# A change to a kernel

A Trainium2 kernel in Tile. Each change is traced through the code before it is run; then its result is given, and at the end why.

## The inputs

From the reference program:

~~~python
D_MODEL = 1024
BATCH = 1
SEQ = 512
DEPTH = 2
DEC_BATCH = 8
DEC_SEQ = 8
PAST_LEN = 4096
PAGE_SIZE = 128
N_MIXERS = 2
N_A = (DEPTH + 1) // 2
N_B = DEPTH // 2
A_WIDTH = 2 * D_MODEL
A_CONV = 3
B_WIDTH = 2 * D_MODEL
B_CONV = 4
B_HEADS = 4
B_DK = B_WIDTH // B_HEADS
B_DV = B_WIDTH // B_HEADS
B_CHUNK = 64
RMS_EPS = 1e-6
LN_EPS = 1e-5
kernel_name = "hybrid_shortconv_mlstm_step"
_drawn_inputs = setup_inputs
def setup_inputs(seed: int = 0) -> dict:
    key = jax.random.key(seed)
    ks = jax.random.split(key, 24)
    f32 = jnp.float32
    def nrm(k, shape, scale):
        return jax.random.normal(k, shape, f32) * scale
    ig_bias = nrm(ks[19], (N_B, B_HEADS), 0.1)
    fg_bias = jnp.linspace(3.0, 6.0, B_HEADS, dtype=f32)[None, :] + nrm(ks[20], (N_B, B_HEADS), 0.01)
    return {
        'x_prompt': nrm(ks[0], (BATCH, SEQ, D_MODEL), 1.0),
        'x_sample': nrm(ks[1], (DEC_BATCH, DEC_SEQ, D_MODEL), 1.0),
        'state_conv_a': nrm(ks[2], (N_A, DEC_BATCH, A_CONV - 1, A_WIDTH), 1.0),
        'state_conv_b': nrm(ks[3], (N_B, DEC_BATCH, B_CONV - 1, B_WIDTH), 1.0),
        'state_C': nrm(ks[4], (N_B, DEC_BATCH, B_HEADS, B_DK, B_DV), B_DK ** -0.5),
        'state_n': nrm(ks[5], (N_B, DEC_BATCH, B_HEADS, B_DK), B_DK ** -0.5),
        'state_m': nrm(ks[6], (N_B, DEC_BATCH, B_HEADS), 1.0),
        'norm_w': 1.0 + nrm(ks[7], (DEPTH, D_MODEL), 0.02),
        'final_norm_w': 1.0 + nrm(ks[8], (D_MODEL,), 0.02),
        'a_w_in': nrm(ks[9], (N_A, D_MODEL, 4 * A_WIDTH), D_MODEL ** -0.5),
        'a_conv_w': nrm(ks[10], (N_A, A_CONV, A_WIDTH), A_CONV ** -0.5),
        'a_w_out': nrm(ks[11], (N_A, A_WIDTH, D_MODEL), A_WIDTH ** -0.5),
        'b_w_in': nrm(ks[12], (N_B, D_MODEL, 2 * B_WIDTH), D_MODEL ** -0.5),
        'b_conv_w': nrm(ks[13], (N_B, B_CONV, B_WIDTH), B_CONV ** -0.5),
        'b_conv_b': nrm(ks[14], (N_B, B_WIDTH), 0.02),
        'b_w_q': nrm(ks[15], (N_B, B_WIDTH, B_HEADS * B_DK), B_WIDTH ** -0.5),
        'b_w_k': nrm(ks[16], (N_B, B_WIDTH, B_HEADS * B_DK), B_WIDTH ** -0.5),
        'b_w_v': nrm(ks[17], (N_B, B_WIDTH, B_HEADS * B_DV), B_WIDTH ** -0.5),
        'b_w_if': nrm(ks[18], (N_B, 3 * B_WIDTH, 2 * B_HEADS), (3 * B_WIDTH) ** -0.5),
        'b_b_if': jnp.concatenate([ig_bias, fg_bias], axis=-1),
        'b_skip': 1.0 + nrm(ks[21], (N_B, B_WIDTH), 0.02),
        'b_onorm_w': 1.0 + nrm(ks[22], (N_B, B_WIDTH), 0.02),
        'b_w_out': nrm(ks[23], (N_B, B_WIDTH, D_MODEL), B_WIDTH ** -0.5),
    }
def setup_inputs(seed=0):
    import zlib
    import numpy as np
    out = dict(_drawn_inputs(seed))
    spreads = {}
    factors = {}
    for name, (base, spread) in spreads.items():
        noise = np.random.default_rng([zlib.crc32(name.encode()), seed]).standard_normal(out[name].shape)
        drawn = base * np.exp(spread * noise) if base else spread * noise
        out[name] = __import__('jax').numpy.asarray(drawn.astype(out[name].dtype))
    for name, factor in factors.items():
        out[name] = (out[name] * factor).astype(out[name].dtype)
    return out
~~~

## The kernel

This version passes the check below. Parts that the changes do not touch are left out, as marked.

~~~python
from collections import deque
from contextlib import ExitStack, nullcontext
import numpy as np
import concourse.bass as bass
from concourse import mybir
F32 = mybir.dt.float32
F32R = mybir.dt.float32r
BF16 = mybir.dt.bfloat16
AF = mybir.ActivationFunctionType
ALU = mybir.AluOpType
PSUM = bass.MemoryType.PSUM
DRAM = bass.MemoryType.DRAM
P = 128
D = 1024
W = 2048
KD = D // P
NW = W // P
NH = 4
NP = 512
NS = 64
NT = NP + NS
# ... lines 22 to 29 left out
    COLS[_name] = _n
    _n += _cnt
NCOL = _n
CST = {}
_n = 0
for _name, _cnt in (("ident", 128), ("ones", 128), ("causal", 128), ("smask", 256), ("sel", 64),
                    ("seln", 4), ("gmask", 4), ("k_low", 1), ("v_low", 1), ("v_one", 2)):
# ... lines 37 to 43 stand in the diff
H0 = 4
H1 = 2
WARM2 = 14
LAG = 6
AHEAD = 2
FH = 2
SECOND = tuple(range(3, 14, 2))
# ... lines 51 to 56 left out
def trunk(tc, io):
    nc = tc.nc
    ctx = ExitStack()
    with ctx:
        act = ctx.enter_context(tc.tile_pool(name="act", bufs=N_SLOT))
        wpool = ctx.enter_context(tc.tile_pool(name="wpool", bufs=2))
        const = ctx.enter_context(tc.tile_pool(name="const", bufs=1))
        small = ctx.enter_context(tc.tile_pool(name="small", bufs=2))
        accs = [None, None]
        bank_tag = ["b1"]
        def accumulators(name, blocks=None):
            for i in (1,) if blocks is None else (1, 0):
                if accs[i] is not None:
                    accs[i][0].close()
                    accs[i] = None
            for i in (0, 1) if blocks else (1,):
                stack = ctx.enter_context(ExitStack())
                accs[i] = stack, stack.enter_context(tc.tile_pool(name=f"{name}{i}", bufs=4, space=PSUM))
        loads = {}
        def load_buffers(tag, name, bufs=None):
            for t in ("C", "raw") if tag == "raw" else ("C",):
                if t in loads:
                    loads.pop(t)[0].close()
            stack = ctx.enter_context(ExitStack())
            loads[tag] = stack, stack.enter_context(tc.tile_pool(name=name, bufs=1)), bufs
        def load_tile(name, tag):
            uid[0] += 1
            return loads[tag][1].tile([P, 2, 512], F32, name=f"{name}{uid[0]}", tag=tag, bufs=loads[tag][2])
        dram = ctx.enter_context(tc.tile_pool(name="dram", bufs=1, space=DRAM))
        uid = [0]
        layer0 = [False]
        def X(n=NT, name="x"):
            if not layer0[0]:
                return T(n, name=name)
            uid[0] += 1
            return loads["C"][1].tile([P, n], F32, name=f"{name}{uid[0]}", tag="X", bufs=7)
        def T(n=NT, dt=F32, name="t"):
            uid[0] += 1
            SLOTS[f"{name}{uid[0]}"] = n
            return act.tile([P, n], dt, name=f"{name}{uid[0]}", tag="T")
        def R(n=NT, name="r"):
            return T(n, F32R, name)
        def mm(name="mm"):
            uid[0] += 1
            return accs[1][1].tile([P, 1024], F32, name=f"{name}{uid[0]}", tag="mm", bufs=2)
        def block(name="blk"):
            uid[0] += 1
            return accs[0][1].tile([P, 512], F32, name=f"{name}{uid[0]}", tag="blk", bufs=4)[:, 0:HT]
        def bank(name="b"):
            uid[0] += 1
            return accs[bank_tag[0] == "b1"][1].tile([P, 512], F32, name=f"{name}{uid[0]}", tag=bank_tag[0], bufs=4)
        def S(shape, dt=F32, name="s", bufs=2):
            uid[0] += 1
            return small.tile(shape, dt, name=f"{name}{uid[0]}", tag=name, bufs=bufs)
        def flat(acc, n=NT):
            return acc[:, 256:256 + n]
        load = nc.sync.dma_start
# ... lines 114 to 120 left out
        def c(name, a=0, b=None):
            o, n = CST[name]
            return cst[:, o + a:o + (n if b is None else b)]
        last_hi, last_act = [], [None]
        def split(src, scale=None, n=NT):
            hi, lo = R(n, "hi"), R(n, "lo")
            if scale is None:
                nc.scalar.copy(hi, src)
                nc.vector.tensor_tensor(lo, src, hi.bitcast(F32), ALU.subtract)
            else:
                last_hi[:] = [nc.scalar.activation(hi, src, AF.Copy, scale=scale).ins]
                nc.vector.scalar_tensor_tensor(lo, src, scale, hi.bitcast(F32), ALU.mult, ALU.subtract)
            return hi, lo
        latest = [None]
        def later_load(**kw):
            with tc.issue_after(latest[0]):
                load(**kw)
        work = deque()
        def run(n=1):
            for _ in range(min(n, len(work))):
                work.popleft()()
# ... lines 142 to 147 left out
        def tick(us):
            if clock[1] is not None:
# ... lines 150 to 155 left out
        def weight_tile():
            return load_tile("wr", "raw").rearrange("p a (k x) -> p (a k) x", x=P)
        def split_weights(raw, i, keep=False):
            if keep:
                hi, lo = [R(512, n).rearrange("p (k x) -> p k x", x=P) for n in ("kh", "kl")]
            else:
                uid[0] += 1
                hi = wpool.tile([P, 4, P], F32R, name=f"wh{uid[0]}", tag="hi", bufs=4)
                lo = wpool.tile([P, 4, P], F32R, name=f"wl{uid[0]}", tag="lo", bufs=4)
            last_act[0] = nc.scalar.copy(hi, raw[:, 4 * i:4 * i + 4, :]).ins
            nc.vector.tensor_tensor(lo, raw[:, 4 * i:4 * i + 4, :], hi.bitcast(F32), ALU.subtract)
            return hi, lo
        def raw_weights(chunk):
            raw = weight_tile()
            latest[0] = load(out=raw, in_=io["wts"][chunk]).ins
            return raw
        def weights(chunk, keep=False, raw=None):
            if raw is None:
                raw = raw_weights(chunk)
            return [split_weights(raw, i, keep) for i in range(2)]
        def step(acc, w, xs, k, first, last, parts=HALVES):
            hi, lo = w[k // 4]
            xh, xl = xs[k]
            for p, (a, x) in enumerate(((hi, xh), (hi, xl), (lo, xh))):
# ... lines 180 to 182 left out
        def products(acc, w, xs, first, last, pops=(), parts=HALVES, hook=None):
            fence = nullcontext
            for k in range(8):
                if hook and hook[0] == k:
                    ins = hook[1]()
                    fence = lambda: tc.issue_after(ins)
                with fence():
                    step(acc, w, xs, k, first, last, parts)
                if k in pops:
                    run()
                tick(0.735 if len(parts) == 2 else 0.36)
        def gemm(chunk0, nchunk, xs, pops=()):
            acc = mm("acc")
            for c_ in range(nchunk):
                products(acc, weights(chunk0 + c_), xs[8 * c_:8 * c_ + 8], c_ == 0, c_ == nchunk - 1, pops)
# ... lines 198 to 205 stand in the diff
        def mixed(xa, xb):
            a, b = T(name="fa"), T(name="fb")
            nc.vector.tensor_tensor(a[:, 0:HT], xa[:, 0:HT], xa[:, HT:NT], ALU.subtract)
            nc.vector.tensor_tensor(a[:, HT:NT], xb[:, HT:NT], a[:, 0:HT], ALU.add)
            nc.vector.tensor_tensor(b[:, 0:HT], xa[:, HT:NT], xb[:, HT:NT], ALU.subtract)
            nc.vector.tensor_tensor(b[:, HT:NT], xb[:, 0:HT], a[:, HT:NT], ALU.subtract)
            return split(a), split(b)
        def blocks_of(a, b, b11, xb):
            (ah, al), (bh, bl), (xh, xl) = a, b, xb
            f, g = slice(0, HT), slice(HT, NT)
            return {"t1": (ah[:, f], al[:, f]), "t2": (ah[:, g], al[:, g]), "t3": (bh[:, f], bl[:, f]),
                    "t4": (bh[:, g], bl[:, g]), "b11": b11, "b21": (xh[:, f], xl[:, f]), "b22": (xh[:, g], xl[:, g])}
        def forms(xa, xb):
            a, b = mixed(xa, xb)
            o = R(name="hl")
            nc.scalar.copy(o[:, 0:HT], xa[:, 0:HT])
# ... lines 222 to 277 stand in the diff
                tt(p, p, m5, ALU.subtract)
                tt(o22, o22, p, ALU.add)
                tt(o12, o12, u, ALU.subtract)
                tt(o12, o12, bw, ALU.add)
                tt(o11, o11, bx, ALU.add)
                tt(o21, o21, by, ALU.add)
                return
            if xs is None:
                tt(o22, p, m5, ALU.subtract)
                nc.scalar.copy(o11, bx)
# ... lines 288 to 301 stand in the diff
            tt(o22, o22 if mid else bv, m5, ALU.subtract)
            for go in mid[3:]:
                go()
# ... lines 305 to 332 stand in the diff
            else:
                q = T(name="sq")
                nc.scalar.activation(q, x, AF.Square)
                eng.tensor_tensor(ssq, ssq, q, ALU.add)
        last_diag, last_sum = [], []
        def rms_columns(ssq, b, fast=False):
            n = ssq[0].shape[1] // b
            sums = bank("sums")[0:b, 0:n]
            for j, t in enumerate(ssq):
                for i in range(n):
                    last_sum[:] = [nc.tensor.matmul(sums[:, i:i + 1], t[:, b * i:b * i + b], c("ones", 0, 1), start=(i + j == 0),
                                                    stop=(i == n - 1 and j == len(ssq) - 1), skip_group_check=True).ins]
            m = S([P, 4], name="ms")[0:b, 0:n]
            nc.vector.tensor_scalar(m, sums, 1.0 / D, 1e-6, ALU.mult, ALU.add)
            r = S([P, 4], name="rs")[0:b, 0:n]
            if fast:
                nc.scalar.activation(r, sums, AF.Abs_reciprocal_sqrt, bias=col("eps")[0:b, :], scale=1.0 / D)
                t = S([P, 4], name="ts")[0:b, 0:n]
                nc.vector.scalar_tensor_tensor(t, r, -0.5, m, ALU.mult, ALU.mult)
                nc.vector.tensor_tensor(t, t, r, ALU.mult)
                nc.vector.scalar_tensor_tensor(r, t, 1.5, r, ALU.add, ALU.mult)
# ... lines 354 to 356 left out
        def rms_spread(r):
            b, n = r.shape
            diag = T(b * n, name="diag")[0:b, :].rearrange("p (i t) -> p i t", t=b)
            acc = bank("rms")[:, 0:b * n]
            for i in range(n):
                last_diag[:] = [nc.vector.tensor_scalar(diag[:, i, :], ident[0:b, 0:b], r[:, i:i + 1], None, ALU.mult).ins]
                last_sum[:] = [nc.tensor.matmul(acc[:, b * i:b * i + b], c("ones")[0:b, :], diag[:, i, :],
                                                start=True, stop=True).ins]
            return acc
        def conv_steps(cv, u, ext, taps):
            n = len(taps)
            h = n - 1
            cs = cv[:, NP:NT].rearrange("p (b t) -> p b t", t=8)
            def first():
                nc.scalar.activation(cv, u, AF.Copy, scale=taps[h])
                nc.vector.tensor_copy(ext[:, :, h:h + 8], u[:, NP:NT].rearrange("p (b t) -> p b t", t=8))
            def tap(s):
                nc.vector.scalar_tensor_tensor(cv[:, s:NP], u[:, 0:NP - s], taps[h - s], cv[:, s:NP],
                                               ALU.mult, ALU.add)
                nc.vector.scalar_tensor_tensor(cs, ext[:, :, h - s:h - s + 8], taps[h - s], cs, ALU.mult, ALU.add)
# ... lines 377 to 380 left out
        load(out=cols, in_=io["cols"])
# ... lines 382 to 385 left out
        def warm_up(n):
            b = bank("warm")
            for _ in range(n):
                ins = nc.tensor.matmul(b[:, 0:256], warm[:, 0:128], warm, start=True, stop=True).ins
            return ins
        accumulators("acc0", False)
        load_buffers("raw", "raw0", 4)
        load_buffers("C", "scratch0")
        layer0[0] = True
        warm_up(WARM)
        nc.scalar.preload_act_table_set("silu_and_others")
        xs, h1, w01 = [], [], [[], []]
        raw01 = [weight_tile() for _ in range(2)]
        for k in range(KD):
            x = T(name="x")
            latest[0] = load(out=x, in_=io["xT"][k]).ins
            xs.append(x)
            if k in (0, 3):
                for c_ in range(2):
                    i = 4 * (k // 3)
                    latest[0] = load(out=raw01[c_][:, i:i + 4, :], in_=io["wts"][c_][:, i:i + 4, :]).ins
        acc01 = [mm("acc") for _ in range(2)]
        for k in range(KD):
            h1.append(split(xs[k], col("norm0", k)))
# ... lines 410 to 428 left out
        fs = []
        def first_blocks(j):
            for x, i in ((xs[2 * j], 2 * j), (xs[2 * j + 1], 2 * j + 1)):
                nc.vector.tensor_scalar(x, x, col("norm0", i), None, ALU.mult)
            b11 = [x[:, 0:HT] for x in h1[2 * j]]
            fs.append(blocks_of(*mixed(xs[2 * j], xs[2 * j + 1]), b11, h1[2 * j + 1]))
        raw_product(acc01[0])
        with tc.issue_after(raw_product(acc01[1])):
            w3 = weights(3)
            for k in range(NSQ, KD):
                sumsq(ssq, xs[k], False)
# ... lines 440 to 444 left out
        for i in range(2):
            nc.scalar.copy(rb[:, 288 * i:288 * i + 288], rms_spread(rc[i]))
# ... lines 447 to 449 left out
        cpa = const.tile([P, NW, 2], F32, name="cpa")
# ... lines 451 to 453 left out
        for f in range(NW):
            if f % 4 == 0:
                ext = T(320, name="ext")
                load(out=ext, in_=io["exa"][f // 4])
            ext_f = ext[:, 80 * (f % 4):80 * (f % 4) + 80].rearrange("p (b t) -> p b t", t=10)
            u, cv = T(name="u"), T(name="cv")
            def gated(u=u, c_=cx[0], x=cx[1]):
                nc.vector.tensor_tensor(c_, c_, rb2, ALU.mult)
                nc.vector.tensor_tensor(u, x, c_, ALU.mult)
# ... lines 463 to 465 left out
            work.append(gated)
            work.extend(conv_steps(cv, u, ext_f, [col("ca0", f), col("ca1", f), col("ca2", f)]))
            work.append(saved)
            second = f in SECOND
            if second:
                block_weights(4 * f + 2, 4 * f + 3)
            zb = [raw_weights(4 * f + i) for i in (2, 3)] if f and not second else None
            if f + 1 < NW:
                cx = [T(name="cx") if f < 11 else X(name="cx") for _ in range(2)]
            if f == 0:
                for i in range(2):
                    acc = mm("acc")
                    products(acc, weights(4 + i), h1, True, True)
                    nc.scalar.copy(cx[i], flat(acc))
                    if i:
                        block_weights(8, 9)
# ... lines 482 to 484 left out
                mark(h1[0][0][:, 0:P], h1[0][0][:, 0:HT])
            elif f + 1 < NW:
                block_pair(4 * f + 4, 4 * f + 5, fs, None, *cx, False, pops=1)
            run(len(work))
            if 0 < f < NW - 2:
                block_weights(4 * f + 8, 4 * f + 9)
            def product(i):
                if f == 0:
                    return raws[i]
                acc = mm("acc")
                products(acc, weights(4 * f + i, raw=zb[i - 2]), h1, True, True)
                return flat(acc)
            z = T(name="z")
            if second:
                b_ = T(name="b")
                block_pair(4 * f + 2, 4 * f + 3, fs, None, z, b_, False)
                za = z
            else:
                za = product(2)
            nc.vector.tensor_tensor(z, za, rb, ALU.mult)
            nc.scalar.activation(z, z, AF.Silu)
            nc.vector.tensor_tensor(cv, b_ if second else product(3), cv, ALU.mult)
            nc.vector.tensor_tensor(cv, cv, z, ALU.mult)
            ya.append(split(cv))
            if f % 4 == 3:
                store(out=io["exa_out"][f // 4], in_=ext)
        load_buffers("C", "states1", 4)
        layer0[0] = False
        store(out=io["cpa_out"], in_=cpa)
        x1s = dram.tile([KD, P, NT], F32, name="x1s")
        ssq = T(name="ssq")
        h2 = []
        for m in range(KD):
            acc = gemm(64 + 2 * m, 2, ya)
            x = T(name="x")
            load(out=x, in_=io["xT"][m])
            nc.vector.tensor_tensor(x, flat(acc), x, ALU.add)
            store(out=x1s[m], in_=x)
            h2.append(split(x, col("norm1", m)))
            sumsq(ssq, x, m == 0)
        cpb = const.tile([P, NW, 3], F32, name="cpb")
        xcs = dram.tile([NW, P, NT], F32, name="xcs")
        xm, fm, us = [], [], []
        raws = []
        for f in range(2):
            acc = gemm(80 + f, 1, h2)
            raws.append(T(name="xm"))
            nc.scalar.copy(raws[f], flat(acc))
# ... lines 533 to 535 left out
        for i in range(2):
            nc.scalar.copy(rb[:, 288 * i:288 * i + 288], rms_spread(rc[i]))
        for f in range(NW):
            if f % 4 == 0:
                ext = T(352, name="ext")
                load(out=ext, in_=io["exb"][f // 4])
# ... lines 542 to 545 left out
            else:
                acc = gemm(80 + f, 1, h2)
                u = T(name="xm")
                if f < NW - 2:
                    nc.vector.tensor_tensor(u, flat(acc), rb, ALU.mult)
                else:
                    nc.scalar.copy(u, flat(acc))
                    nc.vector.tensor_tensor(u, u, rb, ALU.mult)
            us.append(u)
            if f >= 8:
                xm.append(split(u))
# ... lines 557 to 559 left out
            def begin(f=f, u=u, ext_f=ext_f, cv=cv):
                cv.append(T(name="xc"))
                cv.extend(conv_steps(cv[0], u, ext_f, [col(f"cb{j}", f) for j in range(4)]))
                cv[1]()
            def end(f=f, u=u, ext=ext, cv=cv):
# ... lines 565 to 567 left out
                if f % 4 == 3:
                    store(out=io["exb_out"][f // 4], in_=ext)
                if f == NW - 1:
                    store(out=io["cpb_out"], in_=cpb)
            slow.extend([begin] + [lambda s=s, cv=cv: cv[s]() for s in (2, 3, 4)] + [end])
            if f >= LAG:
                for _ in range(5):
                    drip()
            if f == NW - 3:
                block_weights(96, 98)
        gacc = T(name="gacc")
        def gates(group, tiles):
            w = S([P, P], name="wif")
            later_load(out=w, in_=io["wif"][group])
            for a, b, _ in HALVES:
# ... lines 583 to 586 left out
                if (a, group) == (0, 0) or (b, group) == (NT, 0):
                    nc.vector.tensor_copy(gacc[:, a:b], g[:, 0:b - a])
                else:
                    nc.vector.tensor_tensor(gacc[:, a:b], g[:, 0:b - a], gacc[:, a:b], ALU.add)
# ... lines 591 to 607 left out
        vps = [dram.tile([P, 4, 512], F32, name=f"vps{h}") for h in range(NH)]
        kps = [dram.tile([4, P, 512], F32, name=f"kps{h}") for h in range(NH)]
        vss = [dram.tile([P, 2, 512], F32, name=f"vss{h}") for h in range(NH)]
        kss = [dram.tile([P, 2, 512], F32, name=f"kss{h}") for h in range(NH)]
        xc, fc = [], []
        accumulators("acc1")
        bank_tag[0] = "b1"
        mark(xm[0][0][:, 0:P], xm[0][0][:, 0:HT])
        def later_tile(f):
            x = T(name="x")
            later_load(out=x, in_=xcs[f])
            return x
        def mixed_blocks(j):
            fc.append(forms(later_tile(2 * j), later_tile(2 * j + 1)))
        for h in range(NH):
            vt = []
            for dt in (0, 2):
# ... lines 625 to 643 stand in the diff
                st["qn"] = S([P, P], name="qn", bufs=3)
                nc.gpsimd.memset(st["qn"], 0.0)
            t = S([P, 64], name="qm")
            v = [a.rearrange("p (u g t) -> p u g t", u=2, t=8) for a in (q[:, NP:NT], t)]
            o = st["qn"].rearrange("p (g x) -> p g x", x=32)
            nc.gpsimd.tensor_tensor(v[1], v[0], nst[:, st["h"], :, dt, :].unsqueeze(3).broadcast_to([P, 2, 4, 8]), ALU.mult)
            for u in range(2):
                d = o[:, :, 8 * u:8 * u + 8]
                if dt:
                    nc.gpsimd.tensor_tensor(d, d, v[1][:, u], ALU.add)
                else:
                    nc.gpsimd.tensor_copy(d, v[1][:, u])
        later_load(out=nst.rearrange("p h u d g -> p (h u d g)"), in_=io["nst"])
        def unit(h, u, dt):
            uid[0] += 1
            halves = []
            for i in range(2):
                t = load_tile("c", "C")
                later_load(out=t, in_=io["cs"][(h * 2 + u) * 4 + dt][:, 2 * i:2 * i + 2])
                halves.append(t)
            return halves
        def query_state(st, ct, i):
# ... lines 666 to 672 left out
            if i == 7:
                pn = bank("qn")
                nc.tensor.matmul(pn[:, 0:1], st["qn"], c("ones", 0, 1), start=True, stop=True)
                qc = T(513, name="qc")
                nc.scalar.copy(qc[:, 0:512], st["q"])
                nc.vector.tensor_copy(qc[:, 512:513], pn[:, 0:1])
                qcs[st["h"]] = qc
        def scores(st, dt):
            if dt == 0:
                st["s"] = [bank("s") for _ in range(3)]
            sb = st["s"]
            kh, kl = split(st["kt"][dt][:, 0:NP], n=NP)
            qh, ql = split(st["qt"][dt][:, 0:NP], n=NP)
            for p, (a, b) in enumerate(((kh, qh), (kh, ql), (kl, qh))):
# ... lines 687 to 690 left out
                nc.tensor.matmul(sb[1][:, 384:512], a[:, 384:512], b[:, 384:512], start=False, stop=ends["stop"],
                                 skip_group_check=True)
        def sample_scores(st, u):
            sb = st["s"]
            for dt in range(4):
                nc.tensor.matmul(sb[2][:, 256 + 128 * u:384 + 128 * u],
                                 st["kd"][dt // 2][:, 256 * (dt % 2) + 128 * u:256 * (dt % 2) + 128 * u + 128],
                                 st["qp"][dt // 2][:, dt % 2, 128 * u:128 * u + 128], start=(dt == 0), stop=(dt == 3))
            if u == 1:
                ss = [T(512, name="S") for _ in range(3)]
# ... lines 701 to 708 stand in the diff
        def second_norm(ms):
            for m in ms:
                nc.vector.scalar_tensor_tensor(xs[m], xs[m], col("norm1", m), rb, ALU.mult, ALU.mult)
                h2.append(split(xs[m]))
        h2 = []
        heads = [dict(h=h, kt=[], qt=[], kd=[], qp=[]) for h in range(NH)]
        order = [4 * h + dt for h in (3, 0, 1, 2) for dt in range(4)]
        for h in (3, 0, 1, 2):
            st = heads[h]
            for dt in range(4):
                f = 4 * h + dt
                k, q = T(name="k"), T(name="q")
                def next_stage():
                    for m in range(KD):
                        x = T(name="x")
                        load(out=x, in_=x1s[m])
                        xs.append(x)
                    run(len(work))
# ... lines 727 to 735 stand in the diff
                dup = st["kd"][-1][:, 256 * (dt % 2):256 * (dt % 2) + 256]
                spread(k, dup)
                work.append(lambda k=k, dup=dup, h=h, dt=dt: by_token(
                    k, dup, KSCALE, kps[h][dt].rearrange("p (i d) -> p i d", d=128),
                    kss[h][:, :, 128 * dt:128 * dt + 128]))
                last_q = last_act[0]
# ... lines 742 to 751 left out
            work.append(lambda h=h, t=st["kt"]: gates(4 + h, t))
            work.append(lambda h=h, t=st["qt"]: gates(8 + h, t))
            if h == 2:
                break
            work.extend(lambda st=st, dt=dt: scores(st, dt) for dt in range(4))
            work.extend(lambda st=st, u=u: sample_scores(st, u) for u in range(2))
            if h in (3, 0, 1):
                work.extend(lambda h=h, i=i: query_state(heads[h], unit(h, *divmod(i, 4)), i) for i in range(8))
        accumulators("acc2", False)
        load_buffers("raw", "raw2", 2)
        load_buffers("C", "states2", 6)
        zs = {h: [] for h in range(NH)}
        def z_tile(pops=()):
            f = sum(len(x) for x in zs.values())
            acc = gemm(192 + f, 1, h2, pops)
# ... lines 767 to 769 left out
            else:
                nc.scalar.copy(z, flat(acc))
            zs[f // 4].append(z)
        table, last_silu, raw_z = [], [], []
        def silu(out, src):
            with tc.issue_after(table[0]):
                last_silu[:] = [nc.scalar.activation(out, src, AF.Silu).ins]
        def silu_table():
            with tc.issue_after(last_exp[0].ins):
                table.append(nc.scalar.preload_act_table_set("silu_and_others").ins)
            raw_z.extend(t for h in range(NH) for t in zs[h])
        keep = T(name="keep")
        load(out=keep[0:16, :], in_=io["keep"])
# ... lines 783 to 787 left out
        rows = [T(name=n)[0:16, :] for n in ("ig", "fg", "t1", "lf")] + [R(name="Rs")[0:16, :] for _ in range(2)]
        rows += [R(128, name="Rp")[0:16, :] for _ in range(2)] + [T(512, name="bun"), T(384, name="bs"), T(256, name="sm")[0:16, :]]
# ... lines 790 to 792 left out
        for t in rows[4:8]:
            nc.scalar.activation(t, keep[0:16, 0:t.shape[1]], AF.Copy, scale=0.0)
        def gate_rows():
            ig, fg, t1, lf, Rh, Rl, bh, bl, bun, bs, sm = rows
            B, M, Rr = fg, t1, lf
            for a, b, _ in HALVES:
                g = bank("gs")
                nc.tensor.matmul(g[0:64, 0:b - a], c("sel"), gacc[:, a:b], start=True, stop=True)
                nc.vector.tensor_scalar(fg[:, a:b], g[32:48, 0:b - a], g16[:, 1:2], None, ALU.add)
                nc.vector.tensor_scalar(ig[:, a:b], g[0:16, 0:b - a], g16[:, 0:1], None, ALU.add)
            nc.vector.scalar_tensor_tensor(t1, fg, -1.0, fg, ALU.mult, ALU.max)
            nc.scalar.activation(t1, t1, AF.Exp, scale=-1.0)
            nc.vector.tensor_scalar(lf, t1, 1.0, None, ALU.add)
            nc.vector.scalar_tensor_tensor(t1, lf, 1.0, t1, ALU.subtract, ALU.subtract)
            nc.scalar.activation(lf, lf, AF.Ln)
            nc.vector.tensor_tensor(t1, lf, t1, ALU.subtract)
            nc.vector.scalar_tensor_tensor(lf, fg, 0.0, t1, ALU.min, ALU.subtract)
            nc.vector.tensor_tensor_scan(B, keep[0:16, :], lf, 0.0, ALU.mult, ALU.add)
            nc.vector.tensor_tensor_scan(M[:, 0:NP], lf[:, 0:NP], ig[:, 0:NP], 0.0, ALU.add, ALU.max)
            for b in range(8):
                s = slice(NP + 8 * b, NP + 8 * b + 8)
                nc.vector.tensor_tensor_scan(M[:, s], lf[:, s], ig[:, s], g16[:, 2 + b:3 + b], ALU.add, ALU.max)
# ... lines 815 to 894 left out
        def stack(src, scale, lows, out):
            hi = R(512, "sth")[:, 0:src.shape[1]]
# ... lines 897 to 901 left out
        def fetch(name, *srcs, n=512):
            fetched[name] = []
            for src in srcs:
                t = T(n, name="ld")
                load(out=t, in_=src)
                fetched[name].append(t)
# ... lines 908 to 937 left out
        behind = []
# ... lines 939 to 946 left out
        def store_half(after=None):
            while behind:
                n, t = behind.pop(0)
                h, u, dt = units[n // 2]
                ins = store(out=io["cs_out"][(h * 2 + u) * 4 + dt][:, 2 * (n % 2):2 * (n % 2) + 2], in_=t).ins
                if after is not None:
                    tc.add_manual_dep(ins, after.name, mybir.DependencyInfo(mybir.DependencyClass.NoSync,
                                                                            mybir.DependencyReason.DATA))
        def piece(n):
# ... lines 956 to 976 left out
            for j in range(2):
                r = bank("r")
                nc.tensor.matmul(r, kst[2 * i + j][:, 128 * dt:128 * dt + 128], vst[:, 0:512], start=True, stop=True)
                ins = nc.vector.scalar_tensor_tensor(ct[:, j, :], ct[:, j, :], dec[:, o + j:o + j + 1], r,
# ... lines 981 to 1009 left out
        def weighted_keys(h, dt):
            t, = fetched.pop(("k", h, dt))
            hi, lo = R(512, "hi"), R(512, "lo")
# ... lines 1013 to 1049 left out
        def head_norm(h):
            nums = heads[h]["nums"]
            mv = S([P, 5, 2], name="mv")
            ln = S([P, 6, 5], name="ln")
            md, rq, vv, sc, em, tt = [ln[:, i, :] for i in range(6)]
            for i in range(5):
                st6 = S([P, 6], name="st6")
# ... lines 1057 to 1065 left out
            nc.vector.tensor_scalar(vv, vv, 1e-5, None, ALU.add)
            nc.gpsimd.tensor_tensor(sc, vv, half_[:, 0:5], ALU.pow)
            nc.vector.tensor_tensor(sc, sc, rq, ALU.mult)
            nc.vector.scalar_tensor_tensor(tt, mv[:, :, 0], -1.0, sc, ALU.mult, ALU.mult)
            for i in range(5):
                if i % 2:
                    nc.scalar.activation(nums[i][:, 0:512], nums[i][:, 0:512], AF.Identity, bias=tt[:, i:i + 1],
# ... lines 1073 to 1076 left out
        y2 = [None] * NW
        def head_out(h, et):
# ... lines 1079 to 1082 left out
            if et == 0:
# ... lines 1084 to 1086 left out
                for i in range(4):
                    y2[f + i] = T(name="y2")
                    nc.scalar.activation(
                        y2[f + i][:, NP:NT].rearrange("p (u g t) -> p u g t", u=2, t=8),
# ... lines 1091 to 1097 left out
            x, = fetched.pop(("x", f))
            z = zs[h][et]
            nc.vector.scalar_tensor_tensor(o, x, col("skip", f), o, ALU.mult, ALU.add)
            nc.vector.tensor_tensor(o, o, z, ALU.mult)
            y2[f] = o
        def split_out(f):
            y2[f] = split(y2[f])
        def final_state(h, dt):
# ... lines 1106 to 1111 left out
            nc.scalar.copy(t, flat(acc, 514))
            store_act(out=io["cp_out"][4 * h + dt], in_=t)
        def fetch_keys(h, dt):
            fetch(("k", h, dt), kps[h][dt])
        x2 = []
        def fetch_x(m):
            fetch(("x1", m), x1s[m], n=NT)
        def first_half(m, pops=()):
            if m + 1 < KD:
                fetch_x(m + 1)
            x, = fetched.pop(("x1", m))
            acc = mm("acc")
            products(acc, weights(208 + 2 * m), y2[0:8], True, True, pops)
            nc.vector.tensor_tensor(x, flat(acc), x, ALU.add)
            x2.append(x)
# ... lines 1127 to 1132 stand in the diff
        fetch(("ks", 2, 0), kss[2][:, 0, :])
        load_half(0)
        load_half(1)
        gate_rows()
        st = heads[2]
        work.extend(lambda dt=dt: scores(st, dt) for dt in range(4))
        work.extend(lambda u=u: sample_scores(st, u) for u in range(2))
# ... lines 1140 to 1143 left out
        work.append(gate_columns)
        z_tile((4,))
        clock[:] = EARLY, EARLY
        for jt in range(4):
            prep_values(0, jt)
        for dt in range(2):
            fetch_keys(0, dt)
        def decays(h):
# ... lines 1152 to 1157 stand in the diff
        for h in range(NH):
            for it in range(4):
                numerators(h, it)
                run(h == 3)
            if h == 3:
                for m in range(FH, FH + FI):
                    first_half(m)
            for dt in range(2):
# ... lines 1166 to 1172 stand in the diff
            if h < 3 and "vst" not in heads[h + 1] and ("vs", h + 1) not in fetched:
                fetch_stack(h + 1)
            if h == 0:
                decays(2)
                z_tile((1, 3, 5))
            for dt in range(4):
# ... lines 1179 to 1186 left out
            for f in range(4 * h, 4 * h + 4):
                fetch(("x", f), xcs[f], n=NT)
# ... lines 1189 to 1196 left out
            else:
                preps(h + 1)
                if h == 2:
                    work.extend(lambda f=f: split_out(f) for f in range(4, 8))
# ... lines 1201 to 1209 left out
            work.extend(lambda h=h, et=et: head_out(h, et) for et in range(4))
            z_tile((0, 1, 2, 3, 4, 5, 6, 7))
            if h == 2:
                work.append(lambda: "vst" in heads[3] or value_stack(3))
                work.extend(lambda f=f: split_out(f) for f in range(8, 12))
# ... lines 1215 to 1217 left out
        run(len(work))
        for m in range(FH + FI, 4):
            first_half(m)
        work.extend(lambda et=et: head_out(3, et) for et in range(4))
        work.extend(lambda f=f: split_out(f) for f in range(12, 16))
        for m in range(4, KD):
            first_half(m, (0, 3, 6))
        run(len(work))
        with tc.issue_after(last_silu[0]):
            nc.scalar.preload_act_table_set("abs_reciprocal_sqrt_and_small")
        cuts = [slice(0, 320), slice(320, NT)]
        ssq = T(name="ssq")
        sq = [None, None]
        def second_half(m, w, parts, hook=None):
# ... lines 1232 to 1234 left out
            for i in parts:
                x = x2[m][:, cuts[i]]
                n = x.shape[1]
                nc.vector.tensor_tensor(x, acc[:, 512 * i:512 * i + n], x, ALU.add)
                sq[i] = ssq[:, cuts[i]] if m == 0 else T(n, name="sq")
                nc.scalar.activation(sq[i], x, AF.Square)
                if 0 < m < KD - 1:
                    nc.vector.tensor_tensor(ssq[:, cuts[i]], ssq[:, cuts[i]], sq[i], ALU.add)
# ... lines 1243 to 1318 left out
def _arrays(a):
# ... lines 1320 to 1325 left out
    wts = np.concatenate([t.reshape(-1, P, KD, P) for t in (
# ... lines 1327 to 1368 left out
def _results(r):
# ... lines 1370 to 1372 left out
    C = r["cs_out"].reshape(4, 2, 4, P, 4, 512).transpose(1, 4, 0, 2, 3, 5).reshape(8, NH, 512, 512)
# ... lines 1374 to 1399 left out
~~~

## The check

Each version is built for the chip and then run in the instruction-level simulator with its race detector on. The run must end, and the outputs must be finite and agree with the reference within bounds. A version can fail by a data race, a semaphore race, a deadlock, NaN or inf, wrong values, a read of memory that it has not written, or a refusal by the build. The simulator fills memory that was never written with NaN and refuses most reads of bytes that still belong to an earlier tile. Tile gives a tile its slot at its first write; tiles of one tag take their slots in the order in which the code first writes them, while other ready work may be reordered; a deadlock over slots is found when the kernel is built.

## Change 1, to the kernel above

~~~diff
--- before.py
+++ after.py
@@ -37,7 +37,7 @@
     CST[_name] = (_n, _cnt)
     _n += _cnt
 NCST = _n
-N_SLOT = 72
+N_SLOT = 70
 HT = NT // 2
 PACE = 3.45
 NSQ = 4
@@ -198,8 +198,9 @@
             return acc
         def parts_of(src):
             uid[0] += 1
-            hi = wpool.tile([P, 4, P], F32R, name=f"wh{uid[0]}", tag="hi", bufs=4)
-            lo = wpool.tile([P, 4, P], F32R, name=f"wl{uid[0]}", tag="lo", bufs=4)
+            n = src.shape[1]
+            hi, lo = [wpool.tile([P, n, P], F32R, name=f"w{t[0]}{uid[0]}", tag=t if n == 4 else t[0] + "x",
+                                 bufs=4 if n == 4 else 2) for t in ("hi", "lo")]
             last_act[0] = nc.scalar.copy(hi, src).ins
             nc.vector.tensor_tensor(lo, src, hi.bitcast(F32), ALU.subtract)
             return hi, lo
@@ -222,56 +223,70 @@
             nc.vector.tensor_tensor(o[:, HT:NT], xa[:, 0:HT], o[:, 0:HT].bitcast(F32), ALU.subtract)
             return blocks_of(a, b, (o[:, 0:HT], o[:, HT:NT]), split(xb))
         ahead_of = {}
-        def block_weights(c1, c2):
-            r1, r2 = weight_tile(), weight_tile()
-            for r, c_ in ((r1, c1), (r2, c2)):
+        def block_weights(c1, c2, six=False):
+            raws_ = [weight_tile() for _ in range(4 if six else 2)]
+            for r, c_ in zip(raws_, (c1, c2, c1 + 1, c2 + 1)):
                 latest[0] = load(out=r, in_=io["wts"][c_]).ins
-            a11, a12, a21, a22 = [r[:, i:8:2, :] for r in (r1, r2) for i in range(2)]
-            s1, s2 = [X(512, name="ws").rearrange("p (k x) -> p k x", x=P) for _ in range(2)]
-            nc.vector.tensor_tensor(s1, a21, a22, ALU.add)
-            nc.vector.tensor_tensor(s2, s1, a11, ALU.add)
-            ahead_of[c1, c2] = a11, a12, a21, a22, s1, s2
-        def block_pair(c1, c2, fs, xs, out1, out2, add, mid=None, then=None, pops=0):
-            a11, a12, a21, a22, s1, s2 = ahead_of.pop((c1, c2))
+            groups = []
+            for i, n in ((0, 8), (2, 4))[:1 + six]:
+                a11, a12, a21, a22 = [r[:, i_:n:2, :] for r in raws_[i:i + 2] for i_ in range(2)]
+                s1, s2 = ([X(512, name="ws").rearrange("p (k x) -> p k x", x=P) for _ in range(2)] if n == 8 else
+                          X(512, name="ws").rearrange("p (s k x) -> s p k x", s=2, x=P))
+                nc.vector.tensor_tensor(s1, a21, a22, ALU.add)
+                nc.vector.tensor_tensor(s2, s1, a11, ALU.add)
+                groups.append((a11, a12, a21, a22, s1, s2))
+            ahead_of[c1, c2] = groups, raws_[2:]
+        def block_pair(c1, c2, fs, xs, out1, out2, add, mid=None, then=None, pops=0, groups=None,
+                       behind=()):
+            if groups is None:
+                groups, behind = ahead_of.pop((c1, c2))
+            a11, a12, a21, a22, s1, s2 = range(6)
+            fs = [fs[0:4], fs[4:6]]
             o11, o12, o21, o22 = out1[:, 0:HT], out1[:, HT:NT], out2[:, 0:HT], out2[:, HT:NT]
             pu = X(name="pu")
             p, u = pu[:, 0:HT], pu[:, HT:NT]
             tt = nc.vector.tensor_tensor
-            def product(bank_, w, form, start):
-                for j in range(4):
-                    hi, lo = fs[j][form]
-                    for i, (a, x) in enumerate(((w[0], hi), (w[0], lo), (w[1], hi))):
-                        nc.tensor.matmul(bank_, a[:, j, :], x, start=(start and j == 0 and i == 0), stop=(j == 3 and i == 2),
-                                         skip_group_check=True)
+            def product(bank_, block_, form, start):
+                ws = [parts_of(g[block_]) for g in groups]
+                for n, (w, g) in enumerate(zip(ws, fs)):
+                    for j, forms_ in enumerate(g):
+                        hi, lo = forms_[form]
+                        for i, (a, x) in enumerate(((w[0], hi), (w[0], lo), (w[1], hi))):
+                            nc.tensor.matmul(bank_, a[:, j, :], x, start=(start and n + j + i == 0),
+                                             stop=(n == len(groups) - 1 and j == len(g) - 1 and i == 2), skip_group_check=True)
+            def add_up(out, block_):
+                for g in groups:
+                    tt(g[out], g[out], g[block_], ALU.add)
             bx = block("p1")
-            product(bx, parts_of(a11), "b11", True)
+            product(bx, a11, "b11", True)
             by = block("p6")
             nc.scalar.activation(by, bx, AF.Copy, scale=-1.0)
             run(pops)
             bw = block("p5")
-            product(bw, parts_of(s1), "t1", True)
+            product(bw, s1, "t1", True)
             m5 = X(HT, name="m5")
             nc.scalar.copy(m5, bw)
             run(pops)
-            product(by, parts_of(s2), "t2", False)
+            product(by, s2, "t2", False)
             nc.scalar.copy(u, by)
-            tt(s2, s2, a12, ALU.add)
-            product(bx, parts_of(a12), "b21", False)
-            tt(a21, a21, a11, ALU.add)
+            add_up(s2, a12)
+            product(bx, a12, "b21", False)
+            add_up(a21, a11)
             run(pops)
-            product(by, parts_of(a21), "t3", False)
+            product(by, a21, "t3", False)
             if xs is None or add:
                 nc.scalar.copy(p, by)
             else:
                 bv = block("p7")
                 nc.scalar.copy(bv, by)
-            product(bw, parts_of(s2), "b22", False)
+            product(bw, s2, "b22", False)
             run(pops)
-            product(by, parts_of(a22), "t4", False)
+            product(by, a22, "t4", False)
             run(pops)
             mid = list(mid or ())
             for go in mid[0:2]:
                 go()
+            wx = [parts_of(r[:, 4:8, :]) for r in behind]
             if then:
                 block_weights(*then)
             if add:
@@ -288,14 +303,14 @@
                 tt(o12, bw, u, ALU.subtract)
                 nc.scalar.copy(o21, by)
                 return
-            plain(bx, bw, c1 + 1, xs, None)
+            plain(bx, bw, c1 + 1, xs, None, wx[0:1])
             nc.scalar.copy(o11, bx)
             if mid:
                 nc.scalar.copy(o12, bw)
             tt(o12, o12 if mid else bw, u, ALU.subtract)
             for go in mid[2:3]:
                 go()
-            plain(by, bv, c2 + 1, xs, None)
+            plain(by, bv, c2 + 1, xs, None, wx[1:2])
             nc.scalar.copy(o21, by)
             if mid:
                 nc.scalar.copy(o22, bv)
@@ -305,28 +320,31 @@
         def mark(w, x):
             for b in [block("mark") for _ in range(4)]:
                 nc.tensor.matmul(b, w, x, start=True, stop=True)
-        def plain(ba, bb, chunk, xs, start):
-            w = weights(chunk)
-            for k in range(8):
+        def plain(ba, bb, chunk, xs, start, w=()):
+            w = w or weights(chunk)
+            n = 4 * len(w)
+            for k in range(n):
                 (hi, lo), (xh, xl) = w[k // 4], xs[k]
                 for i, (a, x) in enumerate(((hi, xh), (hi, xl), (lo, xh))):
                     for b, t in ((ba, 0), (bb, HT)):
-                        new = start if t == 0 or start is None else True
-                        nc.tensor.matmul(b, a[:, k % 4, :], x[:, t:t + HT], start=bool(new) and k == 0 and i == 0,
-                                         stop=(k == 7 and i == 2), skip_group_check=True)
+                        nc.tensor.matmul(b, a[:, k % 4, :], x[:, t:t + HT], start=bool(start) and k == 0 and i == 0,
+                                         stop=(k == n - 1 and i == 2), skip_group_check=True)
                 if k % 2:
                     run()
                     drip()
-        def gemm_pair(c1, c2, fs, xs, out1, out2, plain_first=False, mid=None, then=None):
+        def gemm_pair(c1, c2, fs, xs, out1, out2, mid=None, then=None):
             if (c1, c2) not in ahead_of:
                 block_weights(c1, c2)
-            if plain_first:
-                for c_, o in ((c1, out1), (c2, out2)):
-                    ba, bb = block(), block()
-                    plain(ba, bb, c_ + 1, xs, True)
-                    nc.scalar.copy(o[:, 0:HT], ba)
-                    nc.scalar.copy(o[:, HT:NT], bb)
-            block_pair(c1, c2, fs, xs, out1, out2, plain_first, mid, then)
+            block_pair(c1, c2, fs, xs, out1, out2, False, mid, then)
+        def gemm_first(c1, c2, fs, xs, out1, out2, mid, then):
+            groups, behind = ahead_of.pop((c1, c2))
+            for r, c_, o in zip(behind, (c1, c2), (out1, out2)):
+                ba, bb = block(), block()
+                plain(ba, bb, c_ + 1, xs, True, [parts_of(r[:, 4:8, :])])
+                nc.scalar.copy(o[:, 0:HT], ba)
+                nc.scalar.copy(o[:, HT:NT], bb)
+            block_pair(c1, c2, fs, None, out1, out2, True, mid, groups=groups[:1])
+            block_pair(c1, c2, fs[4:6], None, out1, out2, True, then=then, groups=groups[1:])
         def sumsq(ssq, x, first, eng=nc.vector):
             if first:
                 nc.scalar.activation(ssq, x, AF.Square)
@@ -625,19 +643,20 @@
                 f = 4 * h + dt
                 pair = [T(name="v") for _ in range(2)]
                 gemm_pair(96 + 2 * f, 98 + 2 * f, fm, xm, *pair, mid=[lambda j=j: mixed_blocks(j) for j in range(4)] if f == NW - 2 else None,
-                          then=(100 + 2 * f, 102 + 2 * f) if f < NW - 2 else (176, 178))
+                          then=(100 + 2 * f, 102 + 2 * f) if f < NW - 2 else (176, 178, True))
                 for i, v in enumerate(pair):
                     vt.append(v)
                     dup = T(256, name="dup")
                     spread(v, dup)
                     s = slice(128 * (dt + i), 128 * (dt + i) + 128)
                     work.append(lambda v=v, dup=dup, h=h, s=s: by_token(v, dup, 1.0, vps[h][:, :, s], vss[h][:, :, s]))
-                if 4 <= f < 12:
-                    work.extend(lambda f=8 + f - 4 + i: xc.append(split(later_tile(f))) for i in range(2))
+                if f in (8, 10):
+                    work.extend(lambda f=f + 4 + i: xc.append(split(later_tile(f))) for i in range(2))
             work.append(lambda h=h, vt=vt: gates(h, vt))
         assert not slow
         Sc, qcs = {}, {}
-        far = [dram.tile([P, 512], F32, name=f"far{i}") for i in range(3)]
+        FAR = (3, 0, 1)
+        far = {h: [dram.tile([P, 512], F32, name=f"far{h}{i}") for i in range(3)] for h in FAR}
         nst = const.tile([P, NH, 2, 4, 4], F32, name="nst")
         def query_norm(st, dt, q):
             if dt == 0:
@@ -701,8 +720,8 @@
                 nc.scalar.activation(ss[0], sb[0], AF.Copy, scale=KSCALE)
                 nc.vector.tensor_scalar(ss[1], sb[1], KSCALE, None, ALU.mult)
                 nc.scalar.activation(ss[2], sb[2], AF.Copy, scale=KSCALE)
-                if st["h"] == 3:
-                    for t, d in zip(ss, far):
+                if st["h"] in far:
+                    for t, d in zip(ss, far[st["h"]]):
                         store(out=d, in_=t)
                 else:
                     Sc[st["h"]] = ss
@@ -727,9 +746,11 @@
                     second_norm(range(KD))
                 if (h, dt) == (2, 3):
                     xs = []
-                gemm_pair(128 + 4 * f, 130 + 4 * f, fc, xc, k, q, plain_first=(h, dt) == (3, 0),
-                          mid=[next_stage] if (h, dt) == (2, 3) else None,
-                          then=next(((128 + 4 * g, 130 + 4 * g) for i, g in enumerate(order) if i and order[i - 1] == f), None))
+                then = next(((128 + 4 * g, 130 + 4 * g, True) for i, g in enumerate(order) if i and order[i - 1] == f), None)
+                if (h, dt) == (3, 0):
+                    gemm_first(128 + 4 * f, 130 + 4 * f, fc, xc, k, q, [lambda j=j: mixed_blocks(j) for j in (4, 5)], then)
+                else:
+                    gemm_pair(128 + 4 * f, 130 + 4 * f, fc, xc, k, q, mid=[next_stage] if (h, dt) == (2, 3) else None, then=then)
                 st["kt"].append(k)
                 if dt % 2 == 0:
                     st["kd"].append(T(512, name="kd"))
@@ -1127,6 +1148,8 @@
         with tc.issue_after(last_q):
             nc.scalar.preload_act_table_set("natural_log_exp_and_others")
         run(len(work))
+        if 0 in far:
+            fetch(("S", 0), *far[0])
         fetch_values(0)
         fetch_stack(0)
         fetch_stack(2)
@@ -1152,6 +1175,8 @@
             work.extend(lambda t=t: decay_scores(h, t) for t in range(3))
         decays(0)
         z_tile((1, 3, 5))
+        if 1 in far:
+            fetch(("S", 1), *far[1])
         decays(1)
         work.extend(lambda t=t: prep_scores(0, t) for t in range(4))
         z_tile((0, 1, 2, 3, 4, 5, 6))
@@ -1166,7 +1191,7 @@
                 weighted_keys(h, dt)
                 fetch_keys(h, dt + 2)
             if h == 0:
-                fetch(("S", 3), *far)
+                fetch(("S", 3), *far[3])
             if h in (0, 3):
                 sample_numerators(h)
                 head_norm(h)
~~~

### Trace

1. The diff, hunk by hunk.
 - `N_SLOT` 72 to 70: two fewer T slots in pool `act`.
 - `parts_of`: block width `n`; n=4 keeps tags `hi`/`lo` (4 buffers), n=2 uses new tags `hx`/`lx` (2 buffers each).
 - `block_weights(..., six)`: four `raw` tiles instead of two, a second group of 2-tile blocks, and a third X tile shared by s1 and s2.
 - `block_pair`: loops over groups, takes forms `fs[0:4]` and `fs[4:6]`, and builds `wx` from the upper halves before `then`.
 - Calls of `plain` receive `wx[0:1]` and `wx[1:2]`.
 - `plain`: optional `w`, n = 4·len(w). `gemm_first` replaces `plain_first`.
 - V loop: last `then` is `(176, 178, True)`; `xc` is filled at f = 8 and 10 only.
 - `far`: now for heads 3, 0, 1. Q/K loop: `then` carries True; forms 4 and 5 are made in `gemm_first`.
 - Fetches of `("S", 0)`, `("S", 1)`, `("S", 3)` from `far`.

2. Space. `N_SLOT` 70 frees two slots; the default T tile of 576 fp32 is 2304 bytes, so about 4608 bytes. `hx` and `lx` take 2·2·(2·128·4) = 4096 bytes. Growth is covered, if that default width is the largest in tag T. The full total cannot be formed from the printed lines.

3. Index coverage for Q/K. The contraction has 16 k-tiles: chunk c1 carries 0..7 and c1+1 carries 8..15. Group 0 slices `r[:, i_:8:2]`, giving 4 tiles per block, with `fc[0..3]` from tiles 0..7. Group 1 slices `r[:, i_:4:2]` of chunk c1+1, giving 2 tiles per block, with `fc[4..5]` = `mixed_blocks(4)`, `(5)`, tiles 8..11. The remainder `r[:, 4:8, :]` is tiles 12..15. Does `xc` match? f=8 gives 12, 13; f=10 gives 14, 15. Yes, and `plain` runs n = 4 over `xs[0..3]`. Coverage is exact.

4. Forms availability. `gemm_first` runs group 0 with `mid` making forms 4 and 5, then a second `block_pair` with `fc[4:6]`. `fc[4:6]` is sliced after the first call returns, so it has two entries, and inside they become `fs[0:4]`. Group 1's blocks are 2 tiles wide, matching. This closes.

5. Start flags. In `product`, `start and n + j + i == 0` marks only the first matmul of the first group, and stop only the last. `by` is seeded by the scalar copy of `-bx` and then accumulated with start False, as before. In `plain` under `gemm_first`, start=True applies to both `ba` and `bb`, which are separate `block()` tiles; the Trainium skill gives one `first_mm` per bank as the safe form. Closed.

6. Raw tiles in the steady Q/K loop. `load_buffers("raw", "raw0", 4)` gives tag `raw` four slots. `block_weights(..., True)` uses all four. Is anything still reading the previous four when the next set is loaded? In `block_pair`, the last use of `a22` is `product(by, a22, "t4", False)`, and `wx = [parts_of(r[:, 4:8, :]) for r in behind]` stands before `if then: block_weights(*then)`. All readers of the old four come earlier in the code. Then `plain(..., wx[0:1])` takes no raw tile. This closes for Q/K, with no raw slot to spare.

7. Raw tiles at the boundary, the last trip of the V loop: h=3, dt=2, f = 14 = NW-2. Here c1 = 96+28 = 124, c2 = 126, and `ahead_of[124, 126]` was made by the f=12 trip with six False, so `behind` = `raws_[2:]` = []. Then `wx = []`. Next, `block_weights(176, 178, True)` runs: `raws_ = [weight_tile() for _ in range(4 if six else 2)]`, loading 176, 178, 177, 179. Tiles 124 and 126 are finished by then, so these four fill the four slots.

8. What follows in the same call? `add` is False and `xs` is `xm`, so neither early return is taken. `plain(bx, bw, c1 + 1, xs, None, wx[0:1])` gets `w = []`, and `w = w or weights(chunk)` calls `weights(125)`. That is `raw_weights(125)`: a fifth tile of tag `raw`. `plain(by, bv, c2 + 1, ...)` then asks for 127, a sixth. Before the change the same place held 2 tiles ahead plus 125 and 127, exactly four.

9. Can one of the four be freed without the load of 125? All of 176..179 are first read for multiplication in `gemm_first`, called from the Q/K loop. Tiles 177 and 179 need `parts_of(r[:, 4:8, :])`, where n = 4, so tag `hi`; 176 and 178 need `parts_of(g[block_])` in group 0, also n = 4, tag `hi`. The `hi` tiles of `split_weights` for chunk 125 come earlier in that tag and are written by `nc.scalar.copy(hi, raw[...])`, which needs raw tile 125. Tiles of one tag are first written in code order, so no later `hi` tile can overtake. The adds into s1 and s2 can run, but they do not end the life of any of the four, since `parts_of` reads remain for each.

10. The cycle is then: load of 125 waits for a `raw` slot; each of the four slots waits for a `hi` copy in `gemm_first`; that copy waits behind the `hi` copy of 125, which waits for the load of 125. Scheduling freedom does not break it.

11. Could the `raw` pool be larger by then? The printed `load_buffers("C", "states1", 4)` closes only tag `C`; `raw0` lives until `load_buffers("raw", "raw2", 2)`, which is printed after the Q/K loop. Lines 591 to 607 are left out and a reopening there cannot be excluded outright. The sizes fit one budget without it: 4 raw + 4 C tiles of 4 KiB, later 2 + 6, both 32 KiB, and the diff alters neither of these buffer counts.

12. Remaining places. `far[h]` is written in `sample_scores` for heads 3, 0, 1; the fetch of `("S", 0)` stands after `run(len(work))`, and head 2 still goes to `Sc`. The consumers in `decay_scores` and `prep_scores` are left out. The unpacking of a rearranged tile into s1, s2 depends on unseen builder behaviour, so the verdict does not rest on it.

13. Weighing: values, flags and coverage close; the step from the V loop to the Q/K loop needs a fifth raw slot where four exist and all four are held by later work. This is certain on every schedule under the printed counts, and slot deadlocks are found when the kernel is built. The forecast is a deadlock over tag `raw` at f = 14.

Verdict before the run: it deadlocks (chance of passing: 6 in 100).

### Result

The version deadlocked.

~~~text
DeadlockException: Deadlock detected!
Tile qn1828_13969 (needed by I-13970, InstMemset from kernel.py::664) is waiting for a slot of tag 'qn' of pool 'small' (bufs=3); all of that tag's slots are held by qn1292_10078, qn1454_11317, qn1641_12638.
Tile wr1180_9467 (needed by I-9468, InstDMACopy from kernel.py::170) is waiting for a slot of tag 'raw' of pool 'raw0' (bufs=4); all of that tag's slots are held by wr1173_9452, wr1174_9453, wr1175_9454, wr1176_9455.
Tile wh1278_9998 (needed by I-10000, InstTensorCopy from kernel.py::204) is waiting for a slot of tag 'hx' of pool 'wpool' (bufs=2); all of that tag's slots are held by wh1273_9973, wh1276_9986.
If the tiles on a line above must be live at the same time, raise bufs= for their tag or give some of them another tag.
  line 1421, in kernel: with tile.TileContext(nc, schedule_with_timeline_sim=True) as tc:
~~~

## Trying a fix

Steps 7 to 10 found it: tile wr1180_9467 (chunk 125) waits for tag raw, bufs=4, held by wr1173_9452 to wr1176_9455, the set 176 to 179. A repair must load 125 and 127 first; deferring only the f = 14 prefetch does that.

~~~diff
--- before.py
+++ after.py
@@ -644,5 +644,7 @@
                 pair = [T(name="v") for _ in range(2)]
                 gemm_pair(96 + 2 * f, 98 + 2 * f, fm, xm, *pair, mid=[lambda j=j: mixed_blocks(j) for j in range(4)] if f == NW - 2 else None,
-                          then=(100 + 2 * f, 102 + 2 * f) if f < NW - 2 else (176, 178, True))
+                          then=(100 + 2 * f, 102 + 2 * f) if f < NW - 2 else None)
+                if f == NW - 2:
+                    block_weights(176, 178, True)
                 for i, v in enumerate(pair):
                     vt.append(v)
~~~

Chunks 125 and 127 now take raw slots before the six-part set; their splits free the slots without any later work, and `gemm_first` still finds key (176, 178). The waits on qn and hx then look like followers. The remaining risk is tag T: six forms need 42 slots plus 8 for `xc` against 70, and the left-out users were never reached by the first run. Passing is more likely than not. Chance of passing: 77 in 100.

The patched version deadlocked.

~~~text
DeadlockException: Deadlock detected!
Tile qn1828_13969 (needed by I-13970, InstMemset from kernel.py::666) is waiting for a slot of tag 'qn' of pool 'small' (bufs=3); all of that tag's slots are held by qn1292_10078, qn1454_11317, qn1641_12638.
Tile hi1487_11558 (needed by I-11560, InstTensorCopy from kernel.py::128) is waiting for a slot of tag 'T' of pool 'act' (bufs=70); all of that tag's slots are held by gacc867_7118, hi1082_8872, hi1085_8890, hi1123_9172, hi1126_9190, hi1155_9412, hi1157_9416, hi1160_9423, hi1166_9437, hi1168_9441, hi1171_9448, hi1188_9551, hi1190_9555, hi1193_9562, hi1202_9637, hi1204_9641, hi1207_9648, hi1253_9925, hi1255_9929, hi1258_9936, hi1264_9950, hi1266_9954, hi1269_9961, hl1159_9420, hl1170_9445, hl1192_9559, hl1206_9645, hl1257_9933, hl1268_9958, k1294_10086, k1330_10381, k1368_10679, k1404_10974, kd [cut]
[cut]
~~~

### A second try, on top of the first

The raw wait is gone; a second fault now shows. The message (cut) has hi1487_11558 waiting for tag T, bufs=70. Recounted, it is likely `kh` in head 3's `scores(1)`: six forms take 42 slots, `xc` 8, `gacc` and `rb` 2, head 3's remaining tiles 10, head 0's 4, and early `ws` tiles, `pu` and `m5` 4, making 70. The change added two forms and a third `ws`, cut `N_SLOT`, and halved `plain` to k < 4, so `run()` pops 4 items per pair against about 20 queued per head. More slots would cost space, so a repair must lower demand: restore the eight pops, write the six-part sums only in the pair that uses them, and put `m5` in the half of `pu` idle on that path.

~~~diff
--- before.py
+++ after.py
@@ -233,6 +233,7 @@
                 s1, s2 = ([X(512, name="ws").rearrange("p (k x) -> p k x", x=P) for _ in range(2)] if n == 8 else
                           X(512, name="ws").rearrange("p (s k x) -> s p k x", s=2, x=P))
-                nc.vector.tensor_tensor(s1, a21, a22, ALU.add)
-                nc.vector.tensor_tensor(s2, s1, a11, ALU.add)
+                if not six:
+                    nc.vector.tensor_tensor(s1, a21, a22, ALU.add)
+                    nc.vector.tensor_tensor(s2, s1, a11, ALU.add)
                 groups.append((a11, a12, a21, a22, s1, s2))
             ahead_of[c1, c2] = groups, raws_[2:]
@@ -247,4 +248,8 @@
             p, u = pu[:, 0:HT], pu[:, HT:NT]
             tt = nc.vector.tensor_tensor
+            if add or behind:
+                for g in groups:
+                    tt(g[s1], g[a21], g[a22], ALU.add)
+                    tt(g[s2], g[s1], g[a11], ALU.add)
             def product(bank_, block_, form, start):
                 ws = [parts_of(g[block_]) for g in groups]
@@ -265,5 +270,5 @@
             bw = block("p5")
             product(bw, s1, "t1", True)
-            m5 = X(HT, name="m5")
+            m5 = X(HT, name="m5") if xs is None or add else p
             nc.scalar.copy(m5, bw)
             run(pops)
@@ -330,5 +335,5 @@
                         nc.tensor.matmul(b, a[:, k % 4, :], x[:, t:t + HT], start=bool(start) and k == 0 and i == 0,
                                          stop=(k == n - 1 and i == 2), skip_group_check=True)
-                if k % 2:
+                if k % 2 or n == 4:
                     run()
                     drip()
~~~

Eight pops per pair let the scores of a head finish in the first pair of the next. At the tightest place, head 1's first scores, 52 + 12 + 2 query results + `pu` make 67, and the splits add at most about 3, within 70. No space is added. The risks are uncounted T tiles in left-out lines, and the later stage, which now fetches scores with two slots fewer. The margin is thin, so the odds are only moderately good. Chance of passing: 66 in 100.

The patched version passed the check.

The run confirms that both deadlocks are gone; the patched version was not run on a chip. No run tested the four hunks of the last patch separately, so none is proven alone. The recount of tag T rests partly on left-out lines, where the `qp` tiles are made, and on a list of holders that the message cuts short. The tries say that a repair must load 125 and 127 first, and must lower the demand on tag T. That is stricter than the rule: more buffers for either tag would also be a repair if the space allows it, and the printed lines do not settle the space. The patch cures both faults for the check. It writes the loads of 176 to 179 after the f = 14 products, where Tile may still start a load once a slot is free, and it no longer writes the Q/K sums one pair ahead.

## Why change 1 failed

The deciding rule for the first fault, first writes of one tag in code order, comes from the check's statement; the slot counts come from the message. Before the change `plain` also called `weights(chunk)` here, but only two tiles were held ahead.

The second fault is capacity in a pool that is written in the order of the code. A slot is taken at the first write and kept until the last use, so both the tiles kept throughout and the pace of the queue count. `plain` calls `run()` inside its loop over k; a shorter loop therefore retires fewer queued items per pair, and `kt` and `qt` wait longer for their last readers.

Before the change 28 slots of forms and 16 of `xc` stood against 72, the two `plain` calls of a pair popped eight items, and the sums took two tiles. How much each of these adds to the wait was not tested separately. The `qn` line stood in both messages and went with the last patch, so it was likely a consequence.

On a chip. The build stops while the instructions are being ordered, so no program exists and nothing reaches a chip.

The trace in hindsight. Steps 7 to 10 decided the first fault and hold. Step 11 rested partly on left-out lines; the message settles it with pool `raw0` and bufs=4. Step 12 left the unpacking of the rearranged tile open; the failing build got past it, and the patched version keeps it. It also left the consumers in `decay_scores` and `prep_scores` open; the patched version passes with them.

A second fault, over tag T, lay behind the first. Step 2 weighed the bytes that two fewer slots set free, but no step counted the tiles that must fit in the 70 left, nor the `run()` calls that go when `plain` stops at n = 4.

To carry over. When a prefetch takes more buffers of a tag, check the trip where the old consumer still loads its own tiles: count the tiles held ahead plus those requested before the first of them can be released. When a loop that also drains a work queue gets shorter, recount how long the queued work keeps its tiles.
